# Retiming the tail of the second attention half, the segment-boundary transposes and updates, and the start-up order of the two-layer hybrid encoder

A Trainium2 kernel in Tile, reviewed for correctness before it was run.

## The reference

~~~python
import math
import jax, jax.numpy as jnp
from jax import lax
import numpy as np
D_MODEL = 2048
BATCH = 1
SEQ = 256
DEPTH = 2
C_A = 512
H_B = 16
HEAD_DIM = 64
C_B = H_B * HEAD_DIM
C_C = 512
POOL_WINDOWS = (2, 4, 8, 16)
N_POOL_GROUPS = len(POOL_WINDOWS)
C_G = C_C // N_POOL_GROUPS
MIX_WIDTH = C_A + C_B + C_C
IN_WIDTH = 2 * C_A + 3 * C_B + C_C
CONV_WIDTH = 31
CONV_HALF = CONV_WIDTH // 2
DILATED_PATTERNS = ((128, 1), (512, 4), (2048, 16))
ATTN_BLOCK = 64
ROT_DIM = HEAD_DIM // 4
ROPE_THETA = 500000.0
FFN_HIDDEN = int(math.ceil((8 * D_MODEL / 3) / 256) * 256)
EPS = 1e-6
NEG = -1e30
kernel_name = "hybrid_conv_dilatedattn_pool_encoder"
def rms_normalize(t):
    tf = t.astype(jnp.float32)
    return tf * lax.rsqrt(jnp.mean(tf * tf, axis=-1, keepdims=True) + EPS)
def rmsnorm(t, g):
    return (rms_normalize(t) * g.astype(jnp.float32)).astype(t.dtype)
def rope_tables(S):
    pos = jnp.arange(S, dtype=jnp.float32)
    inv = ROPE_THETA ** (-jnp.arange(0, ROT_DIM, 2, dtype=jnp.float32) / ROT_DIM)
    ang = pos[:, None] * inv[None, :]
    return jnp.cos(ang), jnp.sin(ang)
def apply_partial_rope(t, cos, sin):
    half = ROT_DIM // 2
    t1 = t[..., :half]
    t2 = t[..., half:ROT_DIM]
    c = cos[None, :, None, :]
    s = sin[None, :, None, :]
    return jnp.concatenate([t1 * c - t2 * s, t2 * c + t1 * s, t[..., ROT_DIM:]], axis=-1)
def conformer_conv(u, w, b, ln_g, ln_b):
    a, gate = jnp.split(u, 2, axis=-1)
    h = a * jax.nn.sigmoid(gate)
    h = lax.conv_general_dilated(
        h, w[:, None, :], window_strides=(1,),
        padding=[(CONV_HALF, CONV_HALF)],
        dimension_numbers=('NWC', 'WIO', 'NWC'),
        feature_group_count=C_A) + b
    hf = h.astype(jnp.float32)
    mu = jnp.mean(hf, axis=-1, keepdims=True)
    var = jnp.mean(jnp.square(hf - mu), axis=-1, keepdims=True)
    hf = (hf - mu) * lax.rsqrt(var + EPS) * ln_g.astype(jnp.float32) + ln_b.astype(jnp.float32)
    return jax.nn.silu(hf).astype(u.dtype)
def banded_dilated_stats(q, k, v, dilation, half):
    B, S, H, E = q.shape
    L = S // dilation
    nb = -(-L // ATTN_BLOCK)
    Lp = nb * ATTN_BLOCK
    qd = q.reshape(B, L, dilation, H, E)
    kd = k.reshape(B, L, dilation, H, E)
    vd = v.reshape(B, L, dilation, H, E)
    pad_q = ((0, 0), (0, Lp - L), (0, 0), (0, 0), (0, 0))
    pad_kv = ((0, 0), (ATTN_BLOCK, Lp - L + ATTN_BLOCK), (0, 0), (0, 0), (0, 0))
    qb = jnp.pad(qd, pad_q).reshape(B, nb, ATTN_BLOCK, dilation, H, E)
    kb = jnp.pad(kd, pad_kv).reshape(B, nb + 2, ATTN_BLOCK, dilation, H, E)
    vb = jnp.pad(vd, pad_kv).reshape(B, nb + 2, ATTN_BLOCK, dilation, H, E)
    kwin = jnp.concatenate([kb[:, :-2], kb[:, 1:-1], kb[:, 2:]], axis=2)
    vwin = jnp.concatenate([vb[:, :-2], vb[:, 1:-1], vb[:, 2:]], axis=2)
    blk = jnp.arange(nb)[:, None]
    jq = blk * ATTN_BLOCK + jnp.arange(ATTN_BLOCK)[None, :]
    jk = (blk - 1) * ATTN_BLOCK + jnp.arange(3 * ATTN_BLOCK)[None, :]
    mask = ((jnp.abs(jk[:, None, :] - jq[:, :, None]) <= half)
            & (jk[:, None, :] >= 0) & (jk[:, None, :] < L))
    scores = jnp.einsum('bnqrhe,bnkrhe->bnrhqk', qb, kwin)
    maskb = mask[None, :, None, None, :, :]
    scores = jnp.where(maskb, scores, NEG)
    m = jnp.max(scores, axis=-1)
    p = jnp.where(maskb, jnp.exp(scores - m[..., None]), 0.0)
    s = jnp.sum(p, axis=-1)
    o = jnp.einsum('bnrhqk,bnkrhe->bnqrhe', p, vwin)
    m = jnp.transpose(m, (0, 1, 4, 2, 3)).reshape(B, Lp, dilation, H)[:, :L].reshape(B, S, H)
    s = jnp.transpose(s, (0, 1, 4, 2, 3)).reshape(B, Lp, dilation, H)[:, :L].reshape(B, S, H)
    o = o.reshape(B, Lp, dilation, H, E)[:, :L].reshape(B, S, H, E)
    return m, s, o
def dilated_attention(qkv, cos, sin):
    B, S, _ = qkv.shape
    q, k, v = jnp.split(qkv.astype(jnp.float32), 3, axis=-1)
    q = apply_partial_rope(q.reshape(B, S, H_B, HEAD_DIM), cos, sin) * (HEAD_DIM ** -0.5)
    k = apply_partial_rope(k.reshape(B, S, H_B, HEAD_DIM), cos, sin)
    v = v.reshape(B, S, H_B, HEAD_DIM)
    ms, ss, os_ = [], [], []
    for window, dilation in DILATED_PATTERNS:
        m, s, o = banded_dilated_stats(q, k, v, dilation, window // (2 * dilation))
        ms.append(m); ss.append(s); os_.append(o)
    m_all = jnp.stack(ms)
    s_all = jnp.stack(ss)
    o_all = jnp.stack(os_)
    wgt = jnp.exp(m_all - jnp.max(m_all, axis=0, keepdims=True))
    num = jnp.sum(wgt[..., None] * o_all, axis=0)
    den = jnp.sum(wgt * s_all, axis=0)
    out = num / den[..., None]
    return out.reshape(B, S, C_B).astype(qkv.dtype)
def pool_mixer(u, w, scale):
    B, S, _ = u.shape
    uf = u.astype(jnp.float32)
    cs = jnp.concatenate([jnp.zeros((B, 1, C_C), jnp.float32), jnp.cumsum(uf, axis=1)], axis=1)
    pos = jnp.arange(S)
    outs = []
    for gi, win in enumerate(POOL_WINDOWS):
        seg = cs[..., gi * C_G:(gi + 1) * C_G]
        lo = jnp.clip(pos - win // 2, 0, S)
        hi = jnp.clip(pos + win - win // 2, 0, S)
        mean = (seg[:, hi] - seg[:, lo]) / (hi - lo).astype(jnp.float32)[None, :, None]
        outs.append(mean - uf[..., gi * C_G:(gi + 1) * C_G])
    pooled = jnp.stack(outs, axis=2)
    mixed = jnp.einsum('bsgc,gcd->bsgd', pooled, w.astype(jnp.float32))
    return (mixed.reshape(B, S, C_C) * scale.astype(jnp.float32)).astype(u.dtype)
def setup_inputs(seed: int = 0) -> dict:
    key = jax.random.key(seed)
    ks = jax.random.split(key, 20)
    f32 = jnp.float32
    def nrm(k, shape, scale):
        return jax.random.normal(k, shape, f32) * scale
    def gain(k, shape):
        return 1.0 + 0.05 * jax.random.normal(k, shape, f32)
    return {
        "x": jax.random.normal(ks[0], (BATCH, SEQ, D_MODEL), f32),
        "w_in": nrm(ks[1], (DEPTH, D_MODEL, IN_WIDTH), D_MODEL ** -0.5),
        "conv_w": nrm(ks[2], (DEPTH, CONV_WIDTH, C_A), CONV_WIDTH ** -0.5),
        "conv_b": nrm(ks[3], (DEPTH, C_A), 0.02),
        "conv_ln_g": gain(ks[4], (DEPTH, C_A)),
        "conv_ln_b": nrm(ks[5], (DEPTH, C_A), 0.02),
        "pool_w": nrm(ks[6], (DEPTH, N_POOL_GROUPS, C_G, C_G), C_G ** -0.5),
        "pool_scale": gain(ks[7], (DEPTH, C_C)),
        "g_mix": gain(ks[8], (DEPTH, MIX_WIDTH)),
        "w_out": nrm(ks[9], (DEPTH, MIX_WIDTH, D_MODEL), MIX_WIDTH ** -0.5),
        "g_pre_mix": gain(ks[10], (DEPTH, D_MODEL)),
        "g_post_mix": gain(ks[11], (DEPTH, D_MODEL)),
        "g_pre_ffn": gain(ks[12], (DEPTH, D_MODEL)),
        "g_post_ffn": gain(ks[13], (DEPTH, D_MODEL)),
        "w_gate": nrm(ks[14], (DEPTH, D_MODEL, FFN_HIDDEN), D_MODEL ** -0.5),
        "w_up": nrm(ks[15], (DEPTH, D_MODEL, FFN_HIDDEN), D_MODEL ** -0.5),
        "w_down": nrm(ks[16], (DEPTH, FFN_HIDDEN, D_MODEL), FFN_HIDDEN ** -0.5),
    }
def reference(x, w_in, conv_w, conv_b, conv_ln_g, conv_ln_b, pool_w, pool_scale, g_mix,
              w_out, g_pre_mix, g_post_mix, g_pre_ffn, g_post_ffn, w_gate, w_up, w_down):
    S = x.shape[1]
    cos, sin = rope_tables(S)
    a_end = 2 * C_A
    b_end = a_end + 3 * C_B
    for l in range(DEPTH):
        h = rmsnorm(x, g_pre_mix[l])
        proj = h @ w_in[l]
        y_a = conformer_conv(proj[..., :a_end], conv_w[l], conv_b[l], conv_ln_g[l], conv_ln_b[l])
        y_b = dilated_attention(proj[..., a_end:b_end], cos, sin)
        y_c = pool_mixer(proj[..., b_end:], pool_w[l], pool_scale[l])
        y = jnp.concatenate([rms_normalize(y_a), rms_normalize(y_b), rms_normalize(y_c)], axis=-1)
        y = (y * g_mix[l].astype(jnp.float32)).astype(x.dtype)
        x = x + rmsnorm(y @ w_out[l], g_post_mix[l])
        h = rmsnorm(x, g_pre_ffn[l])
        f = (jax.nn.silu(h @ w_gate[l]) * (h @ w_up[l])) @ w_down[l]
        x = x + rmsnorm(f, g_post_ffn[l])
    return x
_drawn_inputs = setup_inputs
def setup_inputs(seed=0):
    import zlib
    import numpy as np
    out = dict(_drawn_inputs(seed))
    spreads = {}
    factors = {'conv_ln_b': 4.083}
    for name, (base, spread) in spreads.items():
        noise = np.random.default_rng([zlib.crc32(name.encode()), seed]).standard_normal(out[name].shape)
        drawn = base * np.exp(spread * noise) if base else spread * noise
        out[name] = __import__('jax').numpy.asarray(drawn.astype(out[name].dtype))
    for name, factor in factors.items():
        out[name] = (out[name] * factor).astype(out[name].dtype)
    return out
~~~

## The kernel before

This version passed the check below.

~~~python
from contextlib import ExitStack
import concourse.bass as bass
import concourse.tile as tile
from concourse import mybir
from concourse._compat import with_exitstack
F32 = mybir.dt.float32
F32R = mybir.dt.float32r
AF = mybir.ActivationFunctionType
ALU = mybir.AluOpType
AX = mybir.AxisListType
P = 128
S = 256
NT = S // P
D = 2048
KD = D // P
DEPTH = 2
C_A = 512
C_B = 1024
HALF_B = C_B // 2
HD = 64
ROT = 16
NHH = HALF_B // HD
FFN = 5632
CW = 31
CPAD = CW // 2
EPS = 1e-6
NB = 512
WIN_POOL = (2, 4, 8, 16)
LAG = 4
LEAD = 2
AHEAD = 3
RING = 8
RAW = 4
WARM = 2
@with_exitstack
def hybrid_encoder_kernel(
    ctx: ExitStack,
    tc: tile.TileContext,
    x, w_in, conv_w, conv_b, conv_ln_g, conv_ln_b, pool_w, pool_scale, g_mix,
    w_out, g_pre_mix, g_post_mix, g_pre_ffn, g_post_ffn, w_gate, w_up, w_down,
    c_ident, c_mask, c_rope, c_pool, out,
):
    nc = tc.nc
    ctx.enter_context(tc.manual_schedule())
    cst = ctx.enter_context(tc.tile_pool(name="cst", bufs=1))
    xp = ctx.enter_context(tc.tile_pool(name="xp", bufs=1))
    s4 = ctx.enter_context(tc.tile_pool(name="s4", bufs=23))
    s2 = ctx.enter_context(tc.tile_pool(name="s2", bufs=6))
    sm = ctx.enter_context(tc.tile_pool(name="sm", bufs=3))
    rawp = ctx.enter_context(tc.tile_pool(name="rawp", bufs=RAW))
    hlp = ctx.enter_context(tc.tile_pool(name="hlp", bufs=RING))
    acc0 = ctx.enter_context(tc.tile_pool(name="acc0", bufs=2, space=bass.MemoryType.PSUM))
    acc1 = ctx.enter_context(tc.tile_pool(name="acc1", bufs=2, space=bass.MemoryType.PSUM))
    trp = ctx.enter_context(tc.tile_pool(name="trp", bufs=2, space=bass.MemoryType.PSUM))
    scp = ctx.enter_context(tc.tile_pool(name="scp", bufs=1, space=bass.MemoryType.PSUM))
    pop = ctx.enter_context(tc.tile_pool(name="pop", bufs=1, space=bass.MemoryType.PSUM))
    accp = (acc0, acc1)
    class Job:
        def __init__(self, w, c0, kts, stat, done):
            self.w, self.c0, self.kts, self.stat, self.done = w, c0, kts, stat, done
            self.ps = [None, None]
    groups = []
    segments = []
    def add_jobs(jobs):
        for job in jobs:
            n = len(job.kts)
            for i in range(0, n, 2):
                groups.append((job, i))
    raw_t = {}
    hl_t = {}
    ptr = {"dma": 0, "prep": 0}
    def emit_dma(g):
        job, i = groups[g]
        k0 = job.kts[i][0]
        assert job.kts[i + 1][0] == k0 + 1
        t = rawp.tile([P, 2, NB], F32, tag="raw", name="raw")
        nc.sync.dma_start(
            t,
            job.w[k0 * P : (k0 + 2) * P, job.c0 : job.c0 + NB].rearrange(
                "(k p) n -> p k n", p=P
            ),
        )
        raw_t[g] = t
    def emit_prep(g):
        raw = raw_t.pop(g)
        hl = hlp.tile([P, 2, 2, NB], F32R, tag="hl", name="hl")
        if g == 0:
            nc.vector.tensor_copy(hl[:, 0], raw)
        else:
            nc.scalar.activation(hl[:, 0], raw, AF.Copy)
        hl_t[g] = hl
        lows.append((raw, hl))
    lows = []
    def flush_low():
        while lows:
            raw, hl = lows.pop(0)
            nc.vector.tensor_tensor(hl[:, 1], raw, hl[:, 0].bitcast(F32), ALU.subtract)
    def pump(limit, tail, low=True):
        pump_high(limit, tail)
        if low:
            flush_low()
    def pump_high(limit, tail):
        while ptr["prep"] < min(limit, len(groups)) and ptr["prep"] < tail + RING:
            while ptr["dma"] < min(ptr["prep"] + RAW, len(groups)):
                emit_dma(ptr["dma"])
                ptr["dma"] += 1
            emit_prep(ptr["prep"])
            ptr["prep"] += 1
    def emit_mm(g, t):
        job, i = groups[g]
        n = len(job.kts)
        if i == 0:
            job.ps[t] = accp[t].tile([P, NB], F32, tag=f"acc{t}", name=f"acc{t}")
        ps = job.ps[t]
        hl = hl_t[g]
        for j in range(2):
            xh, xl = job.stat(t, job.kts[i + j][1])
            first = i + j == 0
            last = i + j == n - 1
            nc.tensor.matmul(ps, xh, hl[:, 0, j], start=first, stop=False)
            nc.tensor.matmul(ps, xh, hl[:, 1, j], start=False, stop=False)
            nc.tensor.matmul(ps, xl, hl[:, 0, j], start=False, stop=last)
        if t == 1:
            hl_t.pop(g)
        if i + 2 >= n:
            job.ps[t] = None
            job.done(t, ps)
    tasks = []
    clock = {"step": 0}
    def spawn(gen, delay=0):
        tasks.append([clock["step"] + delay, gen])
    def run_tasks():
        i = 0
        while i < len(tasks):
            due, gen = tasks[i]
            if due <= clock["step"]:
                try:
                    w = next(gen)
                    tasks[i][0] = clock["step"] + (w or 1)
                except StopIteration:
                    tasks.pop(i)
                    continue
            i += 1
        clock["step"] += 1
    used = {}
    def tr_free():
        k = clock["step"]
        if used.get(k):
            return False
        used[k] = True
        return True
    def rsqrt_sum(ss, cols, name):
        part = None
        for c in range(cols - 1):
            new = sm.tile([P, 1], F32, tag="part", name="part")
            if part is None:
                nc.gpsimd.tensor_scalar(new, ss[:, c : c + 1], EPS, None, ALU.add)
            else:
                nc.gpsimd.tensor_scalar(new, ss[:, c : c + 1], part, None, ALU.add)
            part = new
        ms = sm.tile([P, 1], F32, tag="ms", name="ms")
        nc.gpsimd.tensor_scalar(
            ms, ss[:, cols - 1 : cols], EPS if part is None else part, None, ALU.add
        )
        rs = sm.tile([P, 1], F32, tag=name, name=name)
        nc.gpsimd.tensor_tensor(rs, ms, half_neg, ALU.pow)
        return rs
    def sumsq(dst, src, n):
        junk = sm.tile([P, NB], mybir.dt.bfloat16, tag="scratch", name="junk", bufs=1)
        nc.scalar.activation(junk, src, AF.Square, scale=n ** -0.5, accum_out=dst)
    def transpose4(srcs, dst, gcol):
        pst = trp.tile([P, 4, P], F32, tag="tr", name="tr")
        for j in range(4):
            nc.tensor.transpose(pst[:, j], srcs[j], ident)
        if gcol is None:
            nc.scalar.activation(dst[:, 0], pst, AF.Copy)
            nc.vector.tensor_tensor(dst[:, 1], pst, dst[:, 0].bitcast(F32), ALU.subtract)
        else:
            for j in range(4):
                g = gT[:, gcol + j : gcol + j + 1]
                nc.scalar.activation(dst[:, 0, j], pst[:, j], AF.Copy, scale=g)
            for j in range(4):
                g = gT[:, gcol + j : gcol + j + 1]
                nc.vector.scalar_tensor_tensor(
                    dst[:, 1, j], pst[:, j], g, dst[:, 0, j].bitcast(F32),
                    ALU.mult, ALU.subtract,
                )
    def blocks4(ap):
        return [ap[:, j * P : (j + 1) * P] for j in range(4)]
    def hl_tile(name):
        return s4.tile([P, 2, 4, P], F32R, tag="s4", name=name)
    def buf4(name, shape=(P, NT, NB)):
        return s4.tile(list(shape), F32, tag="s4", name=name)
    xT = {}
    yT = {}
    yB = {}
    fT = {}
    rs_in = {}
    def stat_of(store):
        def stat(t, k):
            tl = store[t, k // 4]
            return tl[:, 0, k % 4], tl[:, 1, k % 4]
        return stat
    def xT_first(t, b):
        d = hl_tile("xT")
        transpose4(blocks4(xt[t, b]), d, 4 * b)
        xT[t, b] = d
    outs = {}
    oss = {}
    gpost = {}
    def load_gain(src, l, dst):
        for h in range(2):
            g = s4.tile([P, 2, NB], F32, tag="s4", name="gain")
            nc.sync.dma_start(
                g, src[l, h * 1024 : (h + 1) * 1024].rearrange("(a n) -> a n", a=2)
                .partition_broadcast(P)
            )
            dst[h] = g
    def out_chunk_final(t, n):
        o = outs[n][:, t]
        if n == 0:
            oss[t] = sm.tile([P, 4], F32, tag=f"oss{t}", name="oss")
        sumsq(oss[t][:, n : n + 1], o, D)
        gain = gpost[n // 2][:, n % 2]
        if n < 2 + (t == 0):
            nc.gpsimd.tensor_tensor(o, o, gain, ALU.mult)
            scaled[t, n] = o
        elif n == 2:
            scaled[t, n] = o
        else:
            og = s2.tile([P, NB], F32, tag="s2", name="og")
            nc.vector.tensor_tensor(og, o, gain, ALU.mult)
            scaled[t, n] = og
    scaled = {}
    rs_post = {}
    def residual_scale(t):
        rs_post[t] = rsqrt_sum(oss[t], 4, f"rsp{t}")
    def late_gain():
        o = scaled[1, 2]
        nc.vector.tensor_tensor(o, o, gpost[1][:, 0], ALU.mult)
    def x_update(t, n):
        nc.vector.scalar_tensor_tensor(
            xt[t, n], scaled[t, n], rs_post[t], xt[t, n], ALU.mult, ALU.add
        )
    def x_store(t, n):
        nc.sync.dma_start(
            out[0, t * P : (t + 1) * P, n * NB : (n + 1) * NB], xt[t, n]
        )
    def xT_next(t, n, gcol):
        d = hl_tile("xT")
        transpose4(blocks4(xt[t, n]), d, gcol + 4 * n)
        xT[t, n] = d
    ssx = {}
    def pre_sumsq(t, ns):
        if 0 in ns:
            ssx[t] = sm.tile([P, 4], F32, tag="ssx", name="ssx")
        for n in ns:
            sumsq(ssx[t][:, n : n + 1], xt[t, n], D)
    def pre_scale(t):
        ss = ssx[t]
        rs_in[t] = rsqrt_sum(ss, 4, f"rsin{t}")
    def mixer_jobs(l):
        st = {}
        bc = {}
        def load_layer():
            st["base"] = clock["step"] - 8
            pq = s4.tile([P, 2, NB], F32, tag="s4", name="pq")
            psc = pq[:, 0]
            nc.sync.dma_start(psc, pool_scale[l].partition_broadcast(P))
            pw = pq[:, 1].rearrange("p (g d) -> p g d", g=4)
            nc.sync.dma_start(pw, pool_w[l].rearrange("g c d -> c g d"))
            bc.update(psc=psc, pw=pw, pm=[])
            yield 3
            for t in range(NT):
                m = s4.tile([P, 4, S], F32, tag="s4", name="pm")
                nc.sync.dma_start(m, c_pool[:, t * P : (t + 1) * P].rearrange("g p s -> p g s"))
                bc["pm"].append(m)
                yield 4
            yield 8
            lnp = s4.tile([P, 2, NB], F32, tag="s4", name="lnp")
            nc.sync.dma_start(lnp[:, 0], conv_ln_g[l].partition_broadcast(P))
            nc.sync.dma_start(lnp[:, 1], conv_ln_b[l].partition_broadcast(P))
            bc["lnp"] = lnp
        def gate_done(t, ps):
            if t == 0:
                st["sig"] = buf4("sig")
            nc.scalar.activation(st["sig"][:, t], ps, AF.Sigmoid, scale=rs_in[t])
        def a_done(t, ps):
            if t == 0:
                st["h"] = buf4("h")
                st["hT"] = buf4("hT", (P, 4, S))
            nc.vector.scalar_tensor_tensor(
                st["h"][:, t], ps, rs_in[t], st["sig"][:, t], ALU.mult, ALU.mult
            )
            spawn(a_transpose(t), 2)
        def a_transpose(t):
            pst = trp.tile([P, 4, P], F32, tag="tr", name="tr")
            for j in range(4):
                nc.tensor.transpose(pst[:, j], st["h"][:, t, j * P : (j + 1) * P], ident)
            nc.scalar.activation(
                st["hT"][:, :, t * P : (t + 1) * P], pst, AF.Copy
            )
            if t == NT - 1:
                spawn(conv_task(), 1)
            return
            yield
        def conv_task():
            acc = buf4("cacc", (P, 4, S))
            n = 0
            for k in [CPAD] + [k for k in range(CW) if k != CPAD]:
                lo, hi = max(0, CPAD - k), min(S, S + CPAD - k)
                for c in range(4):
                    w = cwT[:, c, l * CW + k : l * CW + k + 1]
                    src = st["hT"][:, c, lo + k - CPAD : hi + k - CPAD]
                    if k == CPAD:
                        b = gT[:, G_CB + l * 4 + c : G_CB + l * 4 + c + 1]
                        nc.vector.tensor_scalar(acc[:, c], src, w, b, ALU.mult, ALU.add)
                    else:
                        nc.vector.scalar_tensor_tensor(
                            acc[:, c, lo:hi], src, w, acc[:, c, lo:hi], ALU.mult, ALU.add
                        )
                    n += 1
                    if n % 7 in (0, 3):
                        yield
            yA = buf4("yA")
            st["yA"] = yA
            for t in range(NT):
                yield 2
                pst = trp.tile([P, 4, P], F32, tag="tr", name="tr")
                for c in range(4):
                    nc.tensor.transpose(pst[:, c], acc[:, c, t * P : (t + 1) * P], ident)
                yield
                bs = sm.tile([P, 6], F32, tag="bs", name="bs")
                nc.vector.bn_stats(bs, pst.rearrange("p a b -> p (a b)"))
                mv = sm.tile([P, 2], F32, tag="mv", name="mv")
                nc.vector.bn_aggr(mv, bs)
                ve = sm.tile([P, 1], F32, tag="ve", name="ve")
                nc.gpsimd.tensor_scalar(ve, mv[:, 1:2], EPS, None, ALU.add)
                rstd = sm.tile([P, 1], F32, tag="rstd", name="rstd")
                nc.gpsimd.tensor_tensor(rstd, ve, half_neg, ALU.pow)
                yield
                y = yA[:, t]
                nc.vector.tensor_scalar(
                    y, pst.rearrange("p a b -> p (a b)"), mv[:, 0:1], rstd,
                    ALU.subtract, ALU.mult,
                )
                nc.vector.tensor_tensor(y, y, bc["lnp"][:, 0], ALU.mult)
                nc.vector.tensor_tensor(y, y, bc["lnp"][:, 1], ALU.add)
            yield 1
            for t in range(NT):
                nc.scalar.activation(yA[:, t], yA[:, t], AF.Silu)
            for t in range(NT):
                y = yA[:, t]
                ss = sm.tile([P, 1], F32, tag="ssA", name="ssA")
                sumsq(ss, y, C_A)
                rs = rsqrt_sum(ss, 1, "rsA")
                yield
                nc.scalar.activation(y, y, AF.Copy, scale=rs)
                yield
                while not tr_free():
                    yield
                d = hl_tile("yTA")
                transpose4(blocks4(y), d, G_MX + l * KD)
                yT[t, 0] = d
        def pool_done(t, ps):
            if t == 0:
                st["u"] = buf4("u")
            nc.scalar.activation(st["u"][:, t], ps, AF.Copy, scale=rs_in[t])
            if t == NT - 1:
                spawn(pool_task(), 2)
        def pool_task():
            pT = buf4("pT", (P, 4, S))
            for hf in range(2):
                pst = trp.tile([P, 2, S], F32, tag="tr", name="tr")
                for gi in range(2):
                    g = 2 * hf + gi
                    for t in range(NT):
                        nc.tensor.matmul(
                            pst[:, gi], st["u"][:, t, g * P : (g + 1) * P],
                            bc["pm"][t][:, g], start=t == 0, stop=t == NT - 1,
                        )
                nc.scalar.activation(pT[:, 2 * hf : 2 * hf + 2], pst, AF.Copy)
                yield
            yC = buf4("yC")
            yield
            for t in range(NT):
                pst = trp.tile([P, 4, P], F32, tag="tr", name="tr")
                for g in range(4):
                    nc.tensor.matmul(
                        pst[:, g], pT[:, g, t * P : (t + 1) * P], bc["pw"][:, g],
                        start=True, stop=True,
                    )
                y = yC[:, t]
                nc.vector.tensor_tensor(
                    y, pst.rearrange("p a b -> p (a b)"), bc["psc"], ALU.mult
                )
                ss = sm.tile([P, 1], F32, tag="ssC", name="ssC")
                sumsq(ss, y, C_A)
                rs = rsqrt_sum(ss, 1, "rsC")
                yield 2
                nc.scalar.activation(y, y, AF.Copy, scale=rs)
                yield
            while clock["step"] < st["base"] + 62:
                yield
            for t in range(NT):
                while not tr_free():
                    yield
                d = hl_tile("yTC")
                transpose4(blocks4(yC[:, t]), d, G_MX + l * KD + 12)
                yT[t, 3] = d
                yield
        def qk_done(which, hf):
            def done(t, ps):
                if t == 0:
                    st[which, hf] = buf4(which)
                    st[which + "T", hf] = [
                        s4.tile([P, 4, S], F32R, tag="s4", name=which + "T") for _ in range(2)
                    ]
                z = st[which, hf][:, t]
                nc.scalar.activation(z, ps, AF.Copy, scale=rs_in[t])
                zr = z.rearrange("p (h e) -> p h e", e=HD)[:, :, :ROT]
                pr = ps.rearrange("p (h e) -> p h e", e=HD)[:, :, :ROT]
                tab = sm.tile([P, 2, NHH, ROT], F32, tag="scratch", name="rtmp", bufs=1)
                for c in range(2):
                    cb = rope[:, t, c].unsqueeze(1).to_broadcast([P, NHH, ROT])
                    nc.vector.scalar_tensor_tensor(
                        tab[:, c], pr, rs_in[t], cb, ALU.mult, ALU.mult
                    )
                hr = ROT // 2
                nc.vector.tensor_tensor(
                    zr[:, :, :hr], tab[:, 0, :, :hr], tab[:, 1, :, hr:], ALU.subtract
                )
                nc.vector.tensor_tensor(
                    zr[:, :, hr:], tab[:, 0, :, hr:], tab[:, 1, :, :hr], ALU.add
                )
                used[clock["step"] + 3] = True
                spawn(qk_transpose(which, hf, t), 3)
            return done
        def qk_transpose(which, hf, t):
            pst = trp.tile([P, 4, P], F32, tag="tr", name="tr")
            for j in range(4):
                nc.tensor.transpose(
                    pst[:, j], st[which, hf][:, t, j * P : (j + 1) * P], ident
                )
            hi, lo = (a[:, :, t * P : (t + 1) * P] for a in st[which + "T", hf])
            nc.scalar.activation(hi, pst, AF.Copy)
            nc.vector.tensor_tensor(lo, pst, hi.bitcast(F32), ALU.subtract)
            return
            yield
        def v_done(hf):
            def done(t, ps):
                if t == 0:
                    st["v", hf] = [
                        s4.tile([P, NHH, 2, HD], F32R, tag="s4", name="v") for _ in range(NT)
                    ]
                v = st["v", hf][t].rearrange("p (g e) c d -> p g e c d", e=2)
                pv = ps.rearrange("p (g e d) -> p g e d", e=2, d=HD)
                for e in range(2):
                    hi, lo = v[:, :, e, e], v[:, :, e, 1 - e]
                    nc.scalar.activation(hi, pv[:, :, e], AF.Copy, scale=rs_in[t])
                    nc.vector.scalar_tensor_tensor(
                        lo, pv[:, :, e], rs_in[t], hi.bitcast(F32), ALU.mult, ALU.subtract
                    )
            return done
        def head_task(hf, h):
            qT, kT, v = st["qT", hf], st["kT", hf], st["v", hf]
            pr, r0 = h // 2, (h % 2) * HD
            sc = scp.tile([P, NT, S], F32, tag="sc", name="sc")
            pt = s2.tile([P, NT, S], F32, tag="s2", name="pt")
            mx = sm.tile([P, NT], F32, tag="mx", name="mx")
            den = sm.tile([P, NT], F32, tag="den", name="den")
            for t in range(NT):
                for i, (a, b) in enumerate(((0, 0), (0, 1), (1, 0))):
                    nc.tensor.matmul(
                        sc[:, t], qT[a][r0 : r0 + HD, pr, t * P : (t + 1) * P],
                        kT[b][r0 : r0 + HD, pr], start=i == 0, stop=i == 2,
                    )
            for t in range(NT):
                nc.vector.tensor_tensor_reduce(
                    pt[:, t], sc[:, t], mask[:, (1 - t) * P : (1 - t) * P + S], 1.0, -3.0e38, ALU.add, ALU.max,
                    accum_out=mx[:, t : t + 1],
                )
            nmx = sm.tile([P, NT], F32, tag="nmx", name="nmx")
            nc.gpsimd.tensor_scalar(nmx, mx, -(HD ** -0.5), None, ALU.mult)
            yield
            for t in range(NT):
                nc.scalar.activation(
                    pt[:, t], pt[:, t], AF.Exp, bias=nmx[:, t : t + 1], scale=HD ** -0.5,
                    accum_out=den[:, t : t + 1],
                )
            yield
            rden = sm.tile([P, NT], F32, tag="rden", name="rden")
            nc.vector.reciprocal(rden, den)
            for t in range(NT):
                nc.vector.tensor_scalar(pt[:, t], pt[:, t], rden[:, t : t + 1], None, ALU.mult)
            yield 2
            while not tr_free():
                yield
            pst = trp.tile([P, NT, S], F32, tag="tr", name="tr")
            for kt in range(NT):
                for t in range(NT):
                    nc.tensor.transpose(
                        pst[:, kt, t * P : (t + 1) * P], pt[:, t, kt * P : (kt + 1) * P], ident
                    )
            pT = [s2.tile([P, NT, S], F32R, tag="s2", name="pT") for _ in range(2)]
            nc.scalar.activation(pT[0], pst, AF.Copy)
            nc.vector.tensor_tensor(pT[1], pst, pT[0].bitcast(F32), ALU.subtract)
            yield 2
            if h % 2 == 0:
                st["po", hf] = pop.tile([P, 2, S], F32, tag="po", name="po")
            po = st["po", hf]
            n = 0
            for kt in range(NT):
                vv = v[kt][:, h].rearrange("p c d -> p (c d)")
                for b in range(2):
                    nc.tensor.matmul(
                        po[:, h % 2], vv, pT[b][:, kt], start=n == 0, stop=n == 3,
                    )
                    n += 1
            e = h % 2
            r, r2 = slice(e * HD, (e + 1) * HD), slice((1 - e) * HD, (2 - e) * HD)
            if e == 0:
                st["yv", hf] = s2.tile([P, 2, S], F32, tag="s2", name="yv")
            yv = st["yv", hf]
            nc.scalar.activation(yv[r, 1], po[r2, e], AF.Copy)
            nc.vector.tensor_tensor(yv[r, 0], po[r, e], yv[r, 1], ALU.add)
            if h % 2 == 0:
                return
            if pr == 0:
                yB[hf] = [s4.tile([P, 4, S], F32R, tag="s4", name="yB") for _ in range(2)]
            hi, lo = yB[hf]
            col = G_MX + l * KD + 4 + 4 * hf + pr
            sq = sq_acc
            if (hf, pr) != (0, 0):
                sq = s2.tile([P, S], F32, tag="s2", name="sq")
            y, g = yv[:, 0], gT[:, col : col + 1]
            nc.scalar.activation(hi[:, pr], y, AF.Copy, scale=g)
            nc.scalar.activation(sq, y, AF.Square)
            nc.vector.scalar_tensor_tensor(
                lo[:, pr], y, g, hi[:, pr].bitcast(F32), ALU.mult, ALU.subtract
            )
            if sq is not sq_acc:
                nc.gpsimd.tensor_tensor(sq_acc, sq_acc, sq, ALU.add)
            if hf == 1 and pr == 3:
                yield 2
                ssb = scp.tile([P, NT], F32, tag="sc", name="ssb")
                for t in range(NT):
                    nc.tensor.matmul(
                        ssb[:, t : t + 1], sq_acc[:, t * P : (t + 1) * P], ones,
                        start=True, stop=True,
                    )
                ms = sm.tile([P, NT], F32, tag="msb", name="msb")
                nc.vector.tensor_scalar(ms, ssb, 1.0 / C_B, EPS, ALU.mult, ALU.add)
                rs = sm.tile([P, NT], F32, tag="rsb", name="rsb")
                nc.gpsimd.tensor_tensor(
                    rs, ms, half_neg.to_broadcast([P, NT]), ALU.pow
                )
                for t in range(NT):
                    rs_b[t] = rs[:, t : t + 1]
        rs_b = {}
        def attn_task(hf, pace):
            for h in range(NHH):
                spawn(head_task(hf, h))
                yield pace[h % len(pace)]
        def v_last(hf, pace):
            base = v_done(hf)
            def done(t, ps):
                base(t, ps)
                if t == NT - 1:
                    spawn(attn_task(hf, pace), 1)
            return done
        def k_last(hf, pace):
            base = qk_done("k", hf)
            def done(t, ps):
                base(t, ps)
                if t == NT - 1:
                    spawn(attn_task(hf, pace), 5)
            return done
        kin = [(k, k) for k in range(KD)]
        sx = stat_of(xT)
        q0, k0, v0, p0 = 1024, 2048, 3072, 4096
        wl = w_in[l]
        jobs = [
            Job(wl, C_A, kin, sx, gate_done),
            Job(wl, 0, kin, sx, a_done),
            Job(wl, p0, kin, sx, pool_done),
            Job(wl, q0, kin, sx, qk_done("q", 0)),
            Job(wl, k0, kin, sx, qk_done("k", 0)),
            Job(wl, v0, kin, sx, v_last(0, (2,))),
            Job(wl, q0 + HALF_B, kin, sx, qk_done("q", 1)),
            Job(wl, k0 + HALF_B, kin, sx, k_last(1, (1, 2))),
            Job(wl, v0 + HALF_B, kin, sx, v_done(1)),
        ]
        def sy(t, k):
            if 4 <= k < 12:
                hi, lo = (a[:, k % 4, t * P : (t + 1) * P] for a in yB[k // 4 - 1])
                return hi, lo
            tl = yT[t, k // 4]
            return tl[:, 0, k % 4], tl[:, 1, k % 4]
        def ac_done(n):
            def done(t, ps):
                if t == 0:
                    outs[n] = buf4("out")
                nc.scalar.activation(outs[n][:, t], ps, AF.Copy)
            return done
        def b_done(n):
            def done(t, ps):
                o = outs[n][:, t]
                nc.vector.scalar_tensor_tensor(o, ps, rs_b[t], o, ALU.mult, ALU.add)
                out_chunk_final(t, n)
            return done
        ac = [(k, k) for k in (12, 13, 14, 15, 0, 1, 2, 3)]
        bb = [(k, k) for k in range(4, 12)]
        for n in range(4):
            jobs.append(Job(w_out[l], n * NB, ac, sy, ac_done(n)))
        for n in range(4):
            jobs.append(Job(w_out[l], n * NB, bb, sy, b_done(n)))
        return jobs, load_layer
    def ffn_jobs(l):
        sx = stat_of(xT)
        kin = [(k, k) for k in range(KD)]
        sg = {}
        jobs = []
        parts = ((0, 1, 2, 3), (4, 5, 6, 7), (8, 9, 10))
        def gate_done(t, ps):
            sg[t] = s2.tile([P, NB], F32, tag="s2", name="sg")
            nc.scalar.activation(sg[t], ps, AF.Silu, scale=rs_in[t])
        def up_done(c):
            def done(t, ps):
                f = sg.pop(t)
                nc.vector.scalar_tensor_tensor(f, ps, rs_in[t], f, ALU.mult, ALU.mult)
                def tr():
                    d = hl_tile("fT")
                    transpose4(blocks4(f), d, None)
                    fT[t, c] = d
                    return
                    yield
                spawn(tr(), 1)
            return done
        def stat_f(c0):
            def stat(t, k):
                tl = fT[t, c0 + k // 4]
                return tl[:, 0, k % 4], tl[:, 1, k % 4]
            return stat
        def down_done(pi, n):
            def done(t, ps):
                if pi == 0 and t == 0:
                    outs[n] = buf4("out")
                o = outs[n][:, t]
                if pi == 0:
                    nc.scalar.activation(o, ps, AF.Copy)
                else:
                    nc.vector.tensor_tensor(o, ps, o, ALU.add)
                if pi == len(parts) - 1:
                    out_chunk_final(t, n)
            return done
        for pi, cs in enumerate(parts):
            for c in cs:
                jobs.append(Job(w_gate[l], c * NB, kin, sx, gate_done))
                jobs.append(Job(w_up[l], c * NB, kin, sx, up_done(c)))
            kts = [(cs[0] * 4 + k, k) for k in range(4 * len(cs))]
            for n in range(4):
                jobs.append(Job(w_down[l], n * NB, kts, stat_f(cs[0]), down_done(pi, n)))
        return jobs
    G_MX, G_CB = KD, KD + DEPTH * KD
    G_FF = G_CB + DEPTH * 4
    G_PM = G_FF + DEPTH * KD
    NG = G_PM + (DEPTH - 1) * KD
    seg_info = []
    for l in range(DEPTH):
        jobs, load_layer = mixer_jobs(l)
        a = len(groups)
        add_jobs(jobs)
        seg_info.append((a, len(groups), load_layer, (g_post_mix, l), G_FF + l * KD))
        a = len(groups)
        add_jobs(ffn_jobs(l))
        nxt = G_PM + l * KD if l + 1 < DEPTH else None
        seg_info.append((a, len(groups), None, (g_post_ffn, l), nxt))
    warm = s2.tile([P, NB], F32, tag="s2", name="warm")
    nc.vector.memset(warm, 0.0)
    one3 = cst.tile([P, 3], F32, name="one3")
    tbl, half_neg, ones = (one3[:, i : i + 1] for i in range(3))
    nc.gpsimd.memset(tbl, 0.0)
    nc.scalar.activation(tbl, tbl, AF.Sigmoid)
    wps = scp.tile([P, NB], F32, tag="sc", name="wps")
    for i in range(WARM):
        nc.tensor.matmul(wps, warm[:, :P], warm, start=True, stop=True)
    nc.gpsimd.memset(half_neg, -0.5)
    nc.gpsimd.memset(ones, 1.0)
    sq_acc = cst.tile([P, S], F32, name="sq_acc")
    xt = {}
    for t in range(NT):
        for n in range(4):
            xt[t, n] = xp.tile([P, NB], F32, tag=f"x{t}{n}", name=f"x{t}{n}")
    def load_x(t, n):
        nc.sync.dma_start(
            xt[t, n], x[0, t * P : (t + 1) * P, n * NB : (n + 1) * NB]
        )
    ident = cst.tile([P, P], F32, name="ident")
    g0row = s2.tile([P, P], F32, tag="s2", name="g0row")
    nc.sync.dma_start(ident, c_ident)
    nc.scalar.dma_start(g0row[:KD], g_pre_mix[0].rearrange("(k p) -> k p", p=P))
    for n in range(4):
        for t in range(NT):
            load_x(t, n)
            g = 2 * n + t
            if g < RAW:
                emit_dma(g)
    ptr["dma"] = RAW
    gT = cst.tile([P, NG], F32, name="gT")
    cwT = cst.tile([P, 4, DEPTH * CW], F32, name="cwT")
    mask = cst.tile([P, 3 * P], F32, name="mask")
    rope = cst.tile([P, NT, 2, ROT], F32, name="rope")
    def setup_gains():
        pst = trp.tile([P, 4, P], F32, tag="tr", name="tr")
        nc.tensor.transpose(pst[:, 0, :KD], g0row[:KD], ident[:KD, :KD])
        nc.vector.tensor_copy(gT[:, :KD], pst[:, 0, :KD])
    rows = {}
    def load_setup():
        grow = s2.tile([P, P], F32, tag="s2", name="grow")
        cwrow = s2.tile([P, C_A], F32, tag="s2", name="cwrow")
        nc.sync.dma_start(grow[: DEPTH * KD], g_mix.rearrange("l (k p) -> (l k) p", p=P))
        nc.sync.dma_start(
            grow[DEPTH * KD : DEPTH * (KD + 4)], conv_b.rearrange("l (k p) -> (l k) p", p=P)
        )
        r = DEPTH * (KD + 4)
        nc.sync.dma_start(
            grow[r : r + DEPTH * KD], g_pre_ffn.rearrange("l (k p) -> (l k) p", p=P)
        )
        r += DEPTH * KD
        nc.sync.dma_start(
            grow[r : NG - KD], g_pre_mix[1:].rearrange("l (k p) -> (l k) p", p=P)
        )
        nc.sync.dma_start(cwrow[: DEPTH * CW], conv_w.rearrange("l k c -> (l k) c"))
        nc.sync.dma_start(rope, c_rope.rearrange("(t p) c r -> p t c r", p=P))
        nc.sync.dma_start(mask, c_mask)
        rows.update(grow=grow, cwrow=cwrow)
    def setup_rest():
        grow = rows["grow"]
        m = NG - KD
        pst = trp.tile([P, 4, P], F32, tag="tr", name="tr")
        nc.tensor.transpose(pst[:, 0, :m], grow[:m], ident[:m, :m])
        nc.vector.tensor_copy(gT[:, KD:NG], pst[:, 0, :m])
    def setup_conv():
        cwrow = rows["cwrow"]
        pst = trp.tile([P, 4, P], F32, tag="tr", name="tr")
        n = DEPTH * CW
        for c in range(4):
            nc.tensor.transpose(pst[:, c, :n], cwrow[:n, c * P : (c + 1) * P], ident[:n, :n])
        nc.vector.tensor_copy(cwT, pst[:, :, :n])
    setup_gains()
    def trailing(s, n, first_seg):
        if s >= n:
            return s - LEAD - LAG
        if s >= n - LEAD:
            return n - LEAD - LAG - 1
        if first_seg:
            return s - (1 if s < 12 else LAG)
        return s - LAG
    col = None
    for si, (g0, g1, load_layer, post, pre) in enumerate(seg_info):
        n = g1 - g0
        first_seg = si == 0
        last_seg = si == len(seg_info) - 1
        p1 = g0
        end = n + LEAD + LAG
        if first_seg:
            pump(g0 + 1, g0)
            xT_first(0, 0)
            xT_first(1, 0)
            pump(g0 + 2, g0)
        for s in range(end):
            t0 = g0 + s
            t1 = g0 + trailing(s, n, first_seg)
            if 7 <= s < n - 1:
                pump(t0 + 1 + AHEAD, p1)
            if s == n - 22:
                load_gain(*post, gpost)
            if not last_seg:
                if s == end - 1:
                    pump(g1 + 5, p1, low=False)
            if not first_seg and s in (3, 5, 7, 9):
                xT_next(1, (s - 3) // 2, col)
            if s < n:
                emit_mm(t0, 0)
            if s == n - 1:
                residual_scale(0)
            while p1 < g1 and p1 <= t1:
                emit_mm(p1, 1)
                p1 += 1
            if not last_seg and s == n + 2:
                xT_next(0, 0, pre)
                xT_next(0, 1, pre)
            if last_seg:
                if s == n - 1:
                    for c in range(4):
                        x_update(0, c)
                        x_store(0, c)
                if s == end - 1:
                    late_gain()
                    residual_scale(1)
                    for c in range(4):
                        x_update(1, c)
                        x_store(1, c)
            else:
                if s == n - 1:
                    pump(g1 + 2, p1)
                    x_update(0, 0)
                    x_update(0, 1)
                if s == n:
                    x_update(0, 2)
                    nc.scalar.activation(tbl, tbl, AF.Sigmoid if si % 2 else AF.Silu)
                    pump(g1 + 3, p1)
                if s == n + 1:
                    x_update(0, 3)
                if s == n + 2:
                    pump(g1 + 4, p1)
                if s == end - 1:
                    residual_scale(1)
            if first_seg:
                if s < 6:
                    xT_first(s % 2, s // 2 + 1)
                    pump(t0 + 3, p1)
                if s == 6:
                    pump(t0 + 4, p1)
                if s == 1:
                    load_setup()
                if s == 8:
                    setup_rest()
                if s == 10:
                    setup_conv()
                if s == 6:
                    pre_sumsq(0, range(4))
                    pre_scale(0)
                if s == 7:
                    pre_sumsq(1, range(4))
                    pre_scale(1)
            else:
                if s == 0:
                    flush_low()
                    x_update(1, 0)
                if s in (0, 2):
                    xT_next(0, 2 + s // 2, col)
                if s == 5:
                    late_gain()
                if s in (4, 6, 8):
                    x_update(1, s // 2 - 1)
                if s < 7:
                    pump(t0 + 1 + AHEAD, p1)
                if s < 4:
                    pre_sumsq(0, (s,))
                if s == 3:
                    pre_scale(0)
                if s in (5, 6, 8, 9):
                    pre_sumsq(1, (s - 5 - s // 8,))
                if s == 9:
                    pre_scale(1)
            if load_layer is not None and s == 8:
                spawn(load_layer())
            run_tasks()
        col = pre
    assert not tasks
_INS = ["x", "w_in", "conv_w", "conv_b", "conv_ln_g", "conv_ln_b", "pool_w", "pool_scale",
        "g_mix", "w_out", "g_pre_mix", "g_post_mix", "g_pre_ffn", "g_post_ffn", "w_gate",
        "w_up", "w_down"]
_OUTS = [((1, 256, 2048), "float32")]
def _constants():
    import numpy as np
    ident = np.eye(P, dtype=np.float32)
    pos = np.arange(S)
    d = np.arange(-P, S)[None, :] - np.arange(P)[:, None]
    cnt = (np.abs(d) <= 64).astype(np.int64) + (d % 4 == 0) + (d % 16 == 0)
    mask = np.where(cnt > 0, 8.0 * np.log(np.maximum(cnt, 1)), -1e30).astype(np.float32)
    half = ROT // 2
    inv = np.float32(500000.0) ** (-np.arange(0, ROT, 2, dtype=np.float32) / np.float32(ROT))
    ang = (pos.astype(np.float32)[:, None] * inv.astype(np.float32)[None, :]).astype(np.float32)
    rope = np.zeros((S, 2, ROT), np.float32)
    for i, f in enumerate((np.cos, np.sin)):
        rope[:, i, :half] = f(ang)
        rope[:, i, half:] = f(ang)
    pool = np.zeros((4, S, S), np.float32)
    for g, win in enumerate(WIN_POOL):
        for q in range(S):
            lo, hi = max(q - win // 2, 0), min(q + win - win // 2, S)
            pool[g, lo:hi, q] = 1.0 / (hi - lo)
            pool[g, q, q] -= 1.0
    return {"c_ident": ident, "c_mask": mask, "c_rope": rope, "c_pool": pool}
def kernel(**inputs):
    import numpy as _np
    import concourse.bacc as _bacc
    import concourse.tile as _tile
    from concourse import mybir as _mybir
    from concourse.bass_utils import run_bass_kernel_spmd as _run
    nc = _bacc.Bacc("TRN2", target_bir_lowering=False, num_devices=1)
    arrays, args = {}, []
    feeds = [(name, inputs[name]) for name in _INS] + list(_constants().items())
    for name, value in feeds:
        a = _np.ascontiguousarray(value)
        arrays[f"in_{name}_dram"] = a
        args.append(nc.dram_tensor(f"in_{name}_dram", a.shape, _mybir.dt.from_np(a.dtype), kind="ExternalInput").ap())
    for i, (shape, dtype) in enumerate(_OUTS):
        dt = _mybir.dt.from_np(_np.dtype(dtype))
        args.append(nc.dram_tensor(f"out_{i}_dram", shape, dt, kind="ExternalOutput").ap())
    with _tile.TileContext(nc) as tc:
        hybrid_encoder_kernel(tc, *args)
    r = _run(nc, [arrays], core_ids=[0])
    return r.results[0]["out_0_dram"]
~~~

## The change

The change shortens serial chains where the matmul stream waits on other engines. The second attention half starts one step earlier, and its last two heads use one-step gaps. Evacuation of the PV product is split from its matmuls by a step, so the in-order engines do not stall on fresh results.
At segment boundaries, two transposes borrow the idle score and PV PSUM banks, the last add of the four-column square sums moves to the scalar engine, and the residual updates for token tile 1 come a step earlier. A third warm-up matmul and a later first transpose for token tile 1 smooth the start.

~~~diff
--- before.py
+++ after.py
@@ -30,9 +30,9 @@
 LEAD = 2
 AHEAD = 3
 RING = 8
 RAW = 4
-WARM = 2
+WARM = 3
 @with_exitstack
 def hybrid_encoder_kernel(
     ctx: ExitStack,
     tc: tile.TileContext,
@@ -158,19 +158,21 @@
             else:
                 nc.gpsimd.tensor_scalar(new, ss[:, c : c + 1], part, None, ALU.add)
             part = new
         ms = sm.tile([P, 1], F32, tag="ms", name="ms")
-        nc.gpsimd.tensor_scalar(
-            ms, ss[:, cols - 1 : cols], EPS if part is None else part, None, ALU.add
-        )
+        last = ss[:, cols - 1 : cols]
+        if part is None:
+            nc.gpsimd.tensor_scalar(ms, last, EPS, None, ALU.add)
+        else:
+            nc.scalar.activation(ms, last, AF.Identity, bias=part)
         rs = sm.tile([P, 1], F32, tag=name, name=name)
         nc.gpsimd.tensor_tensor(rs, ms, half_neg, ALU.pow)
         return rs
     def sumsq(dst, src, n):
         junk = sm.tile([P, NB], mybir.dt.bfloat16, tag="scratch", name="junk", bufs=1)
         nc.scalar.activation(junk, src, AF.Square, scale=n ** -0.5, accum_out=dst)
-    def transpose4(srcs, dst, gcol):
-        pst = trp.tile([P, 4, P], F32, tag="tr", name="tr")
+    def transpose4(srcs, dst, gcol, pool=trp, tag="tr"):
+        pst = pool.tile([P, 4, P], F32, tag=tag, name="tr")
         for j in range(4):
             nc.tensor.transpose(pst[:, j], srcs[j], ident)
         if gcol is None:
             nc.scalar.activation(dst[:, 0], pst, AF.Copy)
@@ -247,9 +249,10 @@
             out[0, t * P : (t + 1) * P, n * NB : (n + 1) * NB], xt[t, n]
         )
     def xT_next(t, n, gcol):
         d = hl_tile("xT")
-        transpose4(blocks4(xt[t, n]), d, gcol + 4 * n)
+        where = {(1, 0): (scp, "sc"), (1, 1): (pop, "po")}.get((t, n), (trp, "tr"))
+        transpose4(blocks4(xt[t, n]), d, gcol + 4 * n, *where)
         xT[t, n] = d
     ssx = {}
     def pre_sumsq(t, ns):
         if 0 in ns:
@@ -462,8 +465,9 @@
                         lo, pv[:, :, e], rs_in[t], hi.bitcast(F32), ALU.mult, ALU.subtract
                     )
             return done
         def head_task(hf, h):
+            gap = 1 if hf == 1 and h >= NHH - 2 else 2
             qT, kT, v = st["qT", hf], st["kT", hf], st["v", hf]
             pr, r0 = h // 2, (h % 2) * HD
             sc = scp.tile([P, NT, S], F32, tag="sc", name="sc")
             pt = s2.tile([P, NT, S], F32, tag="s2", name="pt")
@@ -492,9 +496,9 @@
             rden = sm.tile([P, NT], F32, tag="rden", name="rden")
             nc.vector.reciprocal(rden, den)
             for t in range(NT):
                 nc.vector.tensor_scalar(pt[:, t], pt[:, t], rden[:, t : t + 1], None, ALU.mult)
-            yield 2
+            yield gap
             while not tr_free():
                 yield
             pst = trp.tile([P, NT, S], F32, tag="tr", name="tr")
             for kt in range(NT):
@@ -504,29 +508,31 @@
                     )
             pT = [s2.tile([P, NT, S], F32R, tag="s2", name="pT") for _ in range(2)]
             nc.scalar.activation(pT[0], pst, AF.Copy)
             nc.vector.tensor_tensor(pT[1], pst, pT[0].bitcast(F32), ALU.subtract)
-            yield 2
+            yield gap
             if h % 2 == 0:
                 st["po", hf] = pop.tile([P, 2, S], F32, tag="po", name="po")
-            po = st["po", hf]
+            po = st["po", hf][:, h % 2]
             n = 0
             for kt in range(NT):
                 vv = v[kt][:, h].rearrange("p c d -> p (c d)")
                 for b in range(2):
                     nc.tensor.matmul(
-                        po[:, h % 2], vv, pT[b][:, kt], start=n == 0, stop=n == 3,
+                        po, vv, pT[b][:, kt], start=n == 0, stop=n == 3,
                     )
                     n += 1
+            yield
             e = h % 2
             r, r2 = slice(e * HD, (e + 1) * HD), slice((1 - e) * HD, (2 - e) * HD)
             if e == 0:
                 st["yv", hf] = s2.tile([P, 2, S], F32, tag="s2", name="yv")
             yv = st["yv", hf]
-            nc.scalar.activation(yv[r, 1], po[r2, e], AF.Copy)
-            nc.vector.tensor_tensor(yv[r, 0], po[r, e], yv[r, 1], ALU.add)
+            nc.scalar.activation(yv[r, 1], po[r2], AF.Copy)
+            nc.vector.tensor_tensor(yv[r, 0], po[r], yv[r, 1], ALU.add)
             if h % 2 == 0:
                 return
+            yield
             if pr == 0:
                 yB[hf] = [s4.tile([P, 4, S], F32R, tag="s4", name="yB") for _ in range(2)]
             hi, lo = yB[hf]
             col = G_MX + l * KD + 4 + 4 * hf + pr
@@ -541,9 +547,9 @@
             )
             if sq is not sq_acc:
                 nc.gpsimd.tensor_tensor(sq_acc, sq_acc, sq, ALU.add)
             if hf == 1 and pr == 3:
-                yield 2
+                yield
                 ssb = scp.tile([P, NT], F32, tag="sc", name="ssb")
                 for t in range(NT):
                     nc.tensor.matmul(
                         ssb[:, t : t + 1], sq_acc[:, t * P : (t + 1) * P], ones,
@@ -573,9 +579,9 @@
             base = qk_done("k", hf)
             def done(t, ps):
                 base(t, ps)
                 if t == NT - 1:
-                    spawn(attn_task(hf, pace), 5)
+                    spawn(attn_task(hf, pace), 4)
             return done
         kin = [(k, k) for k in range(KD)]
         sx = stat_of(xT)
         q0, k0, v0, p0 = 1024, 2048, 3072, 4096
@@ -766,9 +772,8 @@
         end = n + LEAD + LAG
         if first_seg:
             pump(g0 + 1, g0)
             xT_first(0, 0)
-            xT_first(1, 0)
             pump(g0 + 2, g0)
         for s in range(end):
             t0 = g0 + s
             t1 = g0 + trailing(s, n, first_seg)
@@ -817,8 +822,10 @@
                     pump(g1 + 4, p1)
                 if s == end - 1:
                     residual_scale(1)
             if first_seg:
+                if s == 0:
+                    xT_first(1, 0)
                 if s < 6:
                     xT_first(s % 2, s // 2 + 1)
                     pump(t0 + 3, p1)
                 if s == 6:
@@ -840,12 +847,12 @@
                     flush_low()
                     x_update(1, 0)
                 if s in (0, 2):
                     xT_next(0, 2 + s // 2, col)
-                if s == 5:
+                if s == 4:
                     late_gain()
-                if s in (4, 6, 8):
-                    x_update(1, s // 2 - 1)
+                if s in (3, 5, 7):
+                    x_update(1, s // 2)
                 if s < 7:
                     pump(t0 + 1 + AHEAD, p1)
                 if s < 4:
                     pre_sumsq(0, (s,))
~~~

## The check

The check is the build for the chip, then a run in the instruction-level simulator with its race detector on. The run must end, and the outputs must be finite and agree with the reference within bounds. The ways it can end:

A. it passes
B. a data race: two accesses to the same memory (SBUF, PSUM or DRAM) that nothing orders, a PSUM bank conflict among them
C. a semaphore race: a wait that different increments can meet, or an increment or clear that is not ordered with a wait and can change what the wait sees
D. deadlock or hang: instructions wait on each other for ever, whether the build finds the cycle, the simulator stops, or the run times out
E. NaN or inf turns up in an output or on the way
F. wrong values: finite, but they differ from the reference by more than the check allows
G. a read of memory that was never written or still holds another tile's data, or an access out of bounds
H. the build refuses the kernel: no space, an operand or instruction that the hardware rules do not allow, or a check of the builder such as low-precision accumulation
I. the chip stops the program with an error

## The review, before the run

**PSUM budget.** acc0 2 + acc1 2 + trp 2 + scp 1 + pop 1 gives 8 banks. All are taken, so `pop` has exactly one slot.

**PV tile "po" (least trust).** Even heads allocate it and write half 0. Odd heads write half 1. Evacuation now comes one `yield` after the matmuls, so the next pair's first write must come at least one step after the odd head's matmuls.

Timeline of segment 0, where clock equals `s`:
- k1 is groups 56..63, and its t=1 finishes at s=67. `spawn(attn_task(hf, pace), 4)` starts at 71.
- With pace (1, 2), the heads start at 71, 72, 74, 75, 77, 78, 80, 81.
- Head 5 (gap 2): scores 78, exp 79, scale 80, transpose 82, PV 84, evacuation 85.
- Head 6 (gap 1): scores 80, exp 81, scale 82, transpose 83, PV 84.
- Head 7 (gap 1): scores 81, transpose 84, PV 85.

`tr_free` shifts none of these. The first half's last transposes fall at 72 and 73, conv's at 68 and 71, and pool's at 63 and 64. The second half takes 75, 76, 78, 79, 81, 82, 83, 84, all distinct.

In step 84 the task list runs head 5's PV, then head 6's `pop.tile(...)` and its first matmul, then head 7's transposes. Head 5 reads the old tile only in step 85. That gives these waits:
1. Head 6's PV on TensorE needs the only `po` slot, held until head 5's `nc.scalar.activation(yv[r, 1], po[r2], AF.Copy)` and the vector add finish.
2. On ScalarE that copy stands behind head 7's `nc.scalar.activation(pT[0], pst, AF.Copy)` from step 84.
3. Head 7's copy needs its transposes, which stand behind head 6's PV on TensorE.

This is a cycle if each engine keeps written order, which is how `tc.manual_schedule()` reads. The local `po` names the correct old tile but does not free the slot. The old code evacuated in the PV step, with head 6 two steps behind head 5, so it had no such overlap. Layer 1 repeats the same relative timing. The cycle breaks if the scheduler may lift head 7's transposes over the blocked PV.

**s2, 6 slots.** Seven tiles overlap in written order in several places, for example step 60: pt3, pT1×2, pT2×2, yv, pt4. The old version did this too. There VectorE waits for PV on TensorE at step 61, which needs nothing behind the wait. The longer `yv` life adds waits for `sq` at 69, 73, 77, 80 and 83. Each is freed by a TensorE PV or transpose that does not depend on the blocked ScalarE. Safe.

**Other `po` handoffs.** In the first half, head 1 evacuates at 62 and head 2 writes at 62, later in the list. Heads 3/4 are 68/69, 5/6 are 72/74, and the handoff to the second half is 76/77. Safe.

**Accumulation bits.** Each PV group ends before the next starts in that bank. The Trainium skill's PSUM page says a starting matmul clears bits, not data, so half 0 survives. Safe.

**yB and rs_b.** The last pair is written at 87. Group 91 reads it at 91, and `rs_b` is set at 88, before `b_done` at 91. Safe if reached.

**Borrowed banks.** `xT_next(1,0)` and `(1,1)` fill exactly 2 KiB in `sc` and `po`. Earlier users are done by then. Safe.

**Residual order.** `late_gain` at 4 precedes `x_update(1,2)` at 5. Updates at 0, 3, 5, 7 precede transposes at 3, 5, 7, 9 and the sums. Safe.

**Start-up.** `xT_first(1, 0)` is at s=0, and its first use by token tile 1 is at s=1. Safe.

**rsqrt_sum.** `AF.Identity` with bias `part` is the same fp32 add. The skill's ScalarE page lists cheap functions as present in every table set. Safe.

**hl ring.** Group 88 is prepared at 85 in the slot of group 80, released by a step-84 matmul ahead of head 6's PV. Safe.

Chances: A 0.22, B 0.02, C 0.01, D 0.69, E 0.01, F 0.02, G 0.02, H 0.01, I 0.00.

Forecast: D.

## The result

The version deadlocked.

~~~text
DeadlockException: Deadlock detected!
Tile po_2804 (needed by I-2805, InstMatmult from kernel.py::520) is waiting for a slot of tag 'po' (without tag= or offset=, a tile's tag is its name) of pool 'pop' (bufs=1); all of that tag's slots are held by po_2760.
Tile raw_2844 (needed by I-2845, InstDMACopy from kernel.py::77) is waiting for a slot of tag 'raw' (without tag= or offset=, a tile's tag is its name) of pool 'rawp' (bufs=4); all of that tag's slots are held by raw_2697, raw_2735, raw_2778, raw_2818.
If the tiles on a line above must be live at the same time, raise bufs= for their tag or give some of them another tag.
  line 911, in kernel: with _tile.TileContext(nc) as tc:
~~~

## The repair

A later version passed the same check. Against the failing version:

~~~diff
--- before.py
+++ after.py
@@ -466,7 +466,7 @@
                     )
             return done
         def head_task(hf, h):
-            gap = 1 if hf == 1 and h >= NHH - 2 else 2
+            gap = 1
             qT, kT, v = st["qT", hf], st["kT", hf], st["v", hf]
             pr, r0 = h // 2, (h % 2) * HD
             sc = scp.tile([P, NT, S], F32, tag="sc", name="sc")
@@ -525,7 +525,7 @@
             e = h % 2
             r, r2 = slice(e * HD, (e + 1) * HD), slice((1 - e) * HD, (2 - e) * HD)
             if e == 0:
-                st["yv", hf] = s2.tile([P, 2, S], F32, tag="s2", name="yv")
+                st["yv", hf] = pt
             yv = st["yv", hf]
             nc.scalar.activation(yv[r, 1], po[r2], AF.Copy)
             nc.vector.tensor_tensor(yv[r, 0], po[r], yv[r, 1], ALU.add)
@@ -538,7 +538,7 @@
             col = G_MX + l * KD + 4 + 4 * hf + pr
             sq = sq_acc
             if (hf, pr) != (0, 0):
-                sq = s2.tile([P, S], F32, tag="s2", name="sq")
+                sq = yv[:, 1]
             y, g = yv[:, 0], gT[:, col : col + 1]
             nc.scalar.activation(hi[:, pr], y, AF.Copy, scale=g)
             nc.scalar.activation(sq, y, AF.Square)
~~~

## Which parts matter

Each of these was run through the same check:

- only the part of the repair at lines 469 to 469 (from `gap = 1 if hf == 1 and h >= NHH - 2 else 2`) of the failing version: passed the check
- only the part of the repair at lines 528 to 528 (from `st["yv", hf] = s2.tile([P, 2, S], F32, tag="s2", name="yv")`) of the failing version: deadlocked ("DeadlockException: Deadlock detected! / Tile pT_2084 (needed by I-2086, InstTensorTensor from kernel.py::511) is waiting for a slot of tag 's2' of pool 's2' (bufs=6); all of that tag's slots are held by pT_2083, pt_1605, pt_1768, pt_1843, pt_1955, pt_2037. / Tile raw_2134 (needed by I-2135, InstDMACopy from kernel.py::77) is waiting for a slot of tag 'raw' (without tag= or offset=, a tile's tag is its name) of pool 'rawp' (bufs=4); all of that tag's slots are held by raw_1968, raw_1999, raw_2050, raw_2089.")
- only the part of the repair at lines 541 to 541 (from `sq = s2.tile([P, S], F32, tag="s2", name="sq")`) of the failing version: deadlocked, as before

## Why

**The fault.** Two edits combine in `head_task`. The added bare `yield` after the PV matmuls moves the copy out of `po` one step later. `gap = 1 if hf == 1 and h >= NHH - 2 else 2` shortens only heads 6 and 7, so head 6 catches up with head 5.

Pool `pop` has one slot. In segment 0 the second half starts its heads at steps 71, 72, 74, 75, 77, 78, 80, 81.
- Head 5: 78, with PV at +6 = 84 and the copy out at 85.
- Head 6: 80, with PV at +4 = 84.
- Head 7: 81, with transposes at 84.

**Checking against the message.** The fit assumes that tiles and instructions share one counter. `load_gain` in step 82 is included.
- Step 83: `raw_2735` opens the step, and head 4's `po` comes out as 2760.
- Step 84: `raw_2778`. Head 5's PV is 2800–2803, head 6's `po` is 2804, and its first matmul is I-2805. Head 7's transposes are 2810–2813, its ScalarE copy 2816 and its VectorE subtraction 2817.
- Step 85: `raw_2818`, the preparation of group 88 (ScalarE 2821, VectorE 2822), then head 5's ScalarE copy 2835 and vector add 2836.
- Step 86: `raw_2844`.

Every printed number fits, counting back to `raw_2697` at step 82. It cannot be layer 1, because the matmuls of the first two segments alone exceed 2804.

**Who waits for whom.** In code order the waiter, I-2805, comes before the holder's last readers, 2835 and 2836. I-2805 waits on TensorE for the slot of `po_2760`. On ScalarE, 2835 stands behind 2816, which needs transposes 2810–2813, and those stand behind I-2805 on TensorE. VectorE has the same knot through 2817. That is a cycle under per-engine written order.

The `raw` line of the message is a consequence. `raw_2697` belongs to group 88, whose 2821 and 2822 sit behind the stuck 2816 and 2817. `raw_2844` therefore finds no slot.

**The repair.** The run of line 469 alone, `gap = 1`, passed. With one gap for every head, head 5 does PV at 82 and copies out at 83, a step before head 6's PV at 84. The holder's readers now precede the waiter in code order, so this is a cure, not a silenced check. With an equal gap, and no head held back by `tr_free`, the margin between heads 5 and 6 is the two-step start distance minus the one step of the new `yield`.

Line 541 alone deadlocked as before. Line 528 alone deadlocked on `s2`, with `pT_2084` finding one `pT` and five `pt` tiles in the six slots. That line keeps an even head's `pt` alive as `yv`. Neither line is needed for this check.

The other edits (`WARM`, `rsqrt_sum`, the borrowed banks, the update order, the earlier start) all remain in the passing run of line 469, so none of them deadlocks the kernel without the unequal gap.

**Not settled.** Whether gap 2 for every head would pass is not run, nor is dropping the new `yield`. Raising `bufs` for `po`, which the message suggests, would need a ninth PSUM bank, since the pools already take eight. Whether the knot would close without head 7's transposes between the two accesses is also not run.

## On a chip

The build stops, so no program reaches a chip. If the same per-engine order were emitted with its waits it should hang there too, since the Trainium skill's page on debugging hangs lists an unsatisfiable set of dependencies as a cause. The cycle itself rests on the code and the tool message, and nothing was run on a chip.

## The review in hindsight

The review forecast D and named the waiter and the holder, which the message confirms, and a cycle of three waits through TensorE and ScalarE, which the message does not print but fits. The deciding step was writing down start times per head, adding each head's own gap, and then listing step 84 in task order: "head 5's PV, then head 6's `pop.tile(...)` and its first matmul, then head 7's transposes".

It also saw that keeping the old tile in a local `po` names the right memory but does not release the slot. It left one condition open, whether written order binds each engine under `tc.manual_schedule()`. The result agrees with that reading.

It did not foresee the second line of the message, the stalled `raw` tile. That is a consequence of the same block on ScalarE and VectorE, and it did not affect the forecast.

## What to carry to other kernels

When a change splits a tile's write from its last read, or gives some tasks a shorter delay than their neighbours, recompute for every pair of users of a one-slot tag which comes first in code order: the new tile's first write or the old tile's last read. A local reference to the old tile does not free its slot. If the write comes first, look for in-order work behind it that the last read also stands behind, here transposes on TensorE feeding a ScalarE copy.
